# A change to a kernel

A Trainium2 kernel in Tile. Each change is traced through the code before it is run; then its result is given, and at the end why.

## The inputs

From the reference program:

~~~python
D_MODEL = 2048
BATCH = 1
SEQ = 256
DEPTH = 2
N_MIXERS = 2
BLOCK = 128
NEG_INF = -1e30
RMS_EPS = 1e-6
FOX_HEAD_DIM = 64
FOX_HEADS = D_MODEL // FOX_HEAD_DIM
FOX_WIDTH = FOX_HEADS * FOX_HEAD_DIM
FOX_IN = 4 * FOX_WIDTH + FOX_HEADS
SWA_HEAD_DIM = 64
SWA_Q_HEADS = D_MODEL // SWA_HEAD_DIM
SWA_KV_HEADS = SWA_Q_HEADS // 8
SWA_GROUP = SWA_Q_HEADS // SWA_KV_HEADS
SWA_WINDOW = 128
SWA_WIDTH = SWA_Q_HEADS * SWA_HEAD_DIM
SWA_KV_WIDTH = SWA_KV_HEADS * SWA_HEAD_DIM
SWA_IN = 2 * SWA_WIDTH + 2 * SWA_KV_WIDTH
ROPE_THETA = 500000.0
ROT_DIM = SWA_HEAD_DIM // 4
N_FOX_LAYERS = (DEPTH + 1) // 2
N_SWA_LAYERS = DEPTH // 2
kernel_name = "fox_swa_sink_interleaved_gated_hybrid"
_drawn_inputs = setup_inputs
def setup_inputs(seed: int = 0) -> dict:
    key = jax.random.key(seed)
    ks = jax.random.split(key, 10)
    x = jax.random.normal(ks[0], (BATCH, SEQ, D_MODEL), jnp.float32)
    norm_g = 1.0 + 0.02 * jax.random.normal(ks[1], (DEPTH, D_MODEL), jnp.float32)
    fox_w_in = jax.random.normal(ks[2], (N_FOX_LAYERS, D_MODEL, FOX_IN), jnp.float32) * D_MODEL ** -0.5
    fox_b_f = (jnp.linspace(1.0, 6.0, FOX_HEADS, dtype=jnp.float32)[None, :]
               + 0.1 * jax.random.normal(ks[3], (N_FOX_LAYERS, FOX_HEADS), jnp.float32))
    fox_w_out = jax.random.normal(ks[4], (N_FOX_LAYERS, FOX_WIDTH, D_MODEL), jnp.float32) * FOX_WIDTH ** -0.5
    swa_w_in = jax.random.normal(ks[5], (N_SWA_LAYERS, D_MODEL, SWA_IN), jnp.float32) * D_MODEL ** -0.5
    swa_sinks = 0.5 * jax.random.normal(ks[6], (N_SWA_LAYERS, SWA_Q_HEADS), jnp.float32)
    swa_w_out = jax.random.normal(ks[7], (N_SWA_LAYERS, SWA_WIDTH, D_MODEL), jnp.float32) * SWA_WIDTH ** -0.5
    final_g = 1.0 + 0.02 * jax.random.normal(ks[8], (D_MODEL,), jnp.float32)
    return {"x": x, "norm_g": norm_g, "fox_w_in": fox_w_in, "fox_b_f": fox_b_f,
            "fox_w_out": fox_w_out, "swa_w_in": swa_w_in, "swa_sinks": swa_sinks,
            "swa_w_out": swa_w_out, "final_g": final_g}
def setup_inputs(seed=0):
    import zlib
    import numpy as np
    out = dict(_drawn_inputs(seed))
    spreads = {}
    factors = {'norm_g': 6.62, 'swa_sinks': 60.662, 'final_g': 8.166}
    for name, (base, spread) in spreads.items():
        noise = np.random.default_rng([zlib.crc32(name.encode()), seed]).standard_normal(out[name].shape)
        drawn = base * np.exp(spread * noise) if base else spread * noise
        out[name] = __import__('jax').numpy.asarray(drawn.astype(out[name].dtype))
    for name, factor in factors.items():
        out[name] = (out[name] * factor).astype(out[name].dtype)
    return out
~~~

## The kernel

This version passes the check below.

~~~python
from contextlib import ExitStack
import numpy as np
import concourse.bass as bass
import concourse.tile as tile
from concourse import mybir
from concourse.masks import make_identity
from concourse._compat import with_exitstack
F32 = mybir.dt.float32
F32R = mybir.dt.float32r
AF = mybir.ActivationFunctionType
ALU = mybir.AluOpType
AX = mybir.AxisListType
P = 128
S = 256
D = 2048
KT = D // P
H = 32
HD = 64
KVH = 4
ROT = 16
EPS = 1e-6
HP = 200
WARM = 9
V_PARTS = (1, 1, 2, 3, 3, 3, 3)
QK_PARTS = (1, 1, 2, 4, 4, 4)
NORM0 = 82
ROWS0 = 10
FORGET = 6
FORGOT = 20
BIAS = 14
SCALE_DUE = 8
FOX_DUE = ((16, 34, 80), (32, 58, 106))
FOX_FIRST = ((46, 66, 90), (62, 82, 106))
FOX_LAST = ((14, 32, 80), (34, 72, 86))
SWA_DUE = ((16, 40, 52), (44, 64, 74))
SWA_LAST = ((26, 45, 56), (30, 56, 68))
WBUFS = 5
LOOK = WBUFS - 2
NEG = -1e30
LOWEST = -3.4e38
SCALE = HD ** -0.5
@with_exitstack
def trunk(
    ctx: ExitStack,
    tc: tile.TileContext,
    xt_d: bass.AP,
    xtok_d: bass.AP,
    g_d: bass.AP,
    bf_d: bass.AP,
    vf_d: bass.AP,
    fox_in_d: bass.AP,
    fox_out_d: bass.AP,
    swa_in_d: bass.AP,
    swa_out_d: bass.AP,
    sink_d: bass.AP,
    rope_d: bass.AP,
    tail_g_d: bass.AP,
    out_d: bass.AP,
    tail_d: bass.AP,
):
    nc = tc.nc
    def mm(*args, **kw):
        tc.keep_in_program_order(nc.tensor.matmul(*args, **kw))
    def transpose(out, in_, ident):
        tc.keep_in_program_order(nc.tensor.transpose(out, in_, ident))
    cpool = ctx.enter_context(tc.tile_pool(name="const", bufs=1))
    g_sb = cpool.tile([P, 3, KT], F32, name="g_sb")
    nc.scalar.dma_start(out=g_sb, in_=g_d)
    big = ctx.enter_context(tc.tile_pool(name="big", bufs=1))
    wpool = ctx.enter_context(tc.tile_pool(name="weights", bufs=WBUFS))
    work = ctx.enter_context(tc.tile_pool(name="work", bufs=2))
    dram = ctx.enter_context(tc.tile_pool(name="dram", bufs=1, space=bass.MemoryType.DRAM))
    ps_acc = ctx.enter_context(tc.tile_pool(name="ps_acc", bufs=4, space=bass.MemoryType.PSUM))
    ps_s = ctx.enter_context(tc.tile_pool(name="ps_s", bufs=2, space=bass.MemoryType.PSUM))
    ps_t = ctx.enter_context(tc.tile_pool(name="ps_t", bufs=1, space=bass.MemoryType.PSUM))
    ps_y = ctx.enter_context(tc.tile_pool(name="ps_y", bufs=1, space=bass.MemoryType.PSUM))
    xs = big.tile([P, KT, 2, S], F32R, name="xs")
    ys = big.tile([P, KT, 2, S], F32R, name="ys")
    xT = big.tile([P, KT, S], F32, name="xT")
    nc.scalar.dma_start(out=xT[:, 1:2, :], in_=xt_d[:, 1:2, :])
    nc.scalar.preload_act_table_set("natural_log_exp_and_others")
    clock = [0]
    due = {}
    def after(steps, fn):
        due.setdefault(clock[0] + max(steps, 1), []).append(fn)
    def tick():
        clock[0] += 1
        for fn in due.pop(clock[0], ()):
            with tc.high_priority(HP):
                fn()
    bf_sb = cpool.tile([H, 1], F32, name="bf_sb")
    nc.gpsimd.dma_start(out=bf_sb, in_=bf_d)
    ones = cpool.tile([P, P], F32, name="ones")
    nc.vector.memset(ones, 1.0)
    warm = ps_s.tile([P, 512], F32, tag="S", name="warm")
    for _ in range(WARM):
        mm(warm[:, 0:P], ones, ones, start=True, stop=True)
    def fill_where_not(ap, pattern, base, mult):
        nc.gpsimd.affine_select(
            out=ap, in_=ap, compare_op=ALU.is_ge, fill=NEG, base=base,
            pattern=pattern, channel_multiplier=mult,
        )
    def inv_rms(sums, name, columns):
        ps = ps_s.tile([P, 512], F32, tag="S", name=f"ps_{name}")
        for i, a in enumerate(sums):
            mm(ps[:, 0:S], ones, a, start=i == 0, stop=i == len(sums) - 1)
        n = S
        if columns:
            n = S + 2
            for th in range(2):
                for i, a in enumerate(sums):
                    mm(
                        ps[:, S + th : S + th + 1], a[:, th * P : (th + 1) * P], ones[:, 0:1],
                        start=i == 0, stop=i == len(sums) - 1,
                    )
        v = cpool.tile([P, S + 2], F32, tag="rms_v", name=f"v_{name}")[:, 0:n]
        nc.vector.tensor_scalar(v, ps[:, 0:n], 1.0 / D, EPS, op0=ALU.mult, op1=ALU.add)
        r = cpool.tile([P, S + 2], F32, tag="rms_r", name=f"r_{name}", bufs=2)[:, 0:n]
        nc.scalar.activation(r, v, AF.Ln)
        nc.scalar.activation(r, r, AF.Exp, scale=-0.5)
        t = cpool.tile([P, S + 2], F32, tag="rms_t", name=f"t_{name}")[:, 0:n]
        nc.vector.scalar_tensor_tensor(out=t, in0=r, scalar=-0.5, in1=r, op0=ALU.mult, op1=ALU.mult)
        nc.vector.tensor_mul(t, t, v)
        nc.vector.scalar_tensor_tensor(out=r, in0=t, scalar=1.5, in1=r, op0=ALU.add, op1=ALU.mult)
        return r
    def split_x(kt, layer):
        g = g_sb[:, layer, kt : kt + 1]
        nc.scalar.activation(xs[:, kt, 0, :], xT[:, kt, :], AF.Copy, scale=g)
        nc.vector.scalar_tensor_tensor(
            out=xs[:, kt, 1, :], in0=xT[:, kt, :], scalar=g, in1=xs[:, kt, 0, :].bitcast(F32),
            op0=ALU.mult, op1=ALU.subtract,
        )
    class Unit:
        def __init__(self, pieces, kind, consume, n=256, acts=None, halves=True, early=False, acc=None):
            self.kind, self.consume, self.n, self.halves = kind, consume, n, halves
            self.early, self.acc = early, acc or (ps_acc, "acc")
            self.acts = xs if acts is None else acts
            self.parts, kt = [], 0
            for src, sizes in pieces:
                off = 0
                for s in sizes:
                    self.parts.append((src, off, sum(sizes), kt, s))
                    off += s
                    kt += s
            assert kt == KT
            self.ps = [None, None]
    loaded = {}
    STAGES = (("row", S, 4), ("pts", 3 * P, 4), ("gt", 2 * S, 3), ("st", 6 * P, 2))
    state = {"after_norm": []}
    def load(unit, p):
        src, off, total, kt0, s = unit.parts[p]
        n = unit.n
        if off == 0:
            for tag, size, bufs in STAGES:
                if unit.early and total * n <= size:
                    raw = work.tile([P, size], F32, tag=tag, name="wraw", bufs=bufs)
                    break
            else:
                raw = wpool.tile([P, 2048], F32, tag="wraw", name="wraw", bufs=3)
            raw = raw[:, 0 : total * n].rearrange("p (k n) -> p k n", n=n)
            nc.sync.dma_start(out=raw, in_=src)
            unit.raw = raw
        raw = unit.raw[:, off : off + s, :]
        w = wpool.tile([P, 2048], F32R, tag="w", name="w")
        w = w[:, 0 : 2 * s * n].rearrange("p (k h n) -> p k h n", h=2, n=n)
        state["split"] = nc.scalar.copy(w[:, :, 0, :], raw)
        nc.vector.tensor_tensor(
            out=w[:, :, 1, :], in0=raw, in1=w[:, :, 0, :].bitcast(F32), op=ALU.subtract
        )
        loaded[unit, p] = w
    def block(unit, p, c):
        _, _, _, kt0, s = unit.parts[p]
        w, a = loaded[unit, p], unit.acts
        if p == 0:
            pool, tag = unit.acc
            unit.ps[c] = pool.tile([P, 512], F32, tag=tag, name="acc")
        n = unit.n if unit.kind == "tok" else S
        both, ps = unit.ps[c], unit.ps[c][:, 0:n]
        cs = slice(c * P, (c + 1) * P)
        def operands(i):
            kt = kt0 + i
            if unit.kind == "tok":
                return a[:, kt, 0, cs], a[:, kt, 1, cs], w[:, i]
            return w[:, i, 0, cs], w[:, i, 1, cs], a[:, kt]
        first, last = kt0 == 0, kt0 + s == KT
        ops = [operands(i) for i in range(s)]
        if unit.halves:
            for i, (sh, _, mv) in enumerate(ops):
                mm(both, sh, mv.rearrange("p h n -> p (h n)"), start=first and i == 0, stop=False)
                if i % 2:
                    tick()
            if s % 2:
                tick()
            for i, (_, sl, mv) in enumerate(ops):
                mm(ps, sl, mv[:, 0, :], start=False, stop=last and i == s - 1)
                if i % 2:
                    tick()
        else:
            for i, (sh, sl, mv) in enumerate(ops):
                mm(ps, sh, mv[:, 0, :], start=first and i == 0, stop=False)
                mm(ps, sh, mv[:, 1, :], start=False, stop=False)
                mm(ps, sl, mv[:, 0, :], start=False, stop=last and i == s - 1)
                tick()
        if p == len(unit.parts) - 1:
            unit.consume(c, unit.ps[c])
    def low_half(ps):
        s = work.tile([P, S], F32, tag="row", name="half", bufs=4)
        nc.scalar.copy(s, ps[:, S : 2 * S])
        return s
    def whole(src, kind, consume, **kw):
        return Unit([(src[q], [4, 4]) for q in range(2)], kind, consume, **kw)
    def silu(z):
        e = work.tile([P, 2, S], F32, tag="gate_e", name="gate_e", bufs=1)[:, 0 : z.shape[1], :]
        nc.scalar.activation(e, z, AF.Abs)
        nc.scalar.activation(e, e, AF.Exp, scale=-1.0)
        nc.scalar.activation(e, e, AF.Ln, bias=1.0)
        nc.vector.scalar_tensor_tensor(
            out=e, in0=z, scalar=0.0, in1=e, op0=ALU.min, op1=ALU.subtract
        )
        nc.scalar.activation(e, e, AF.Exp)
        nc.vector.tensor_mul(z, z, e)
    def gate_consumer(get_r, group, singly=False):
        def consume(c, ps):
            if c == 0:
                group.gt = work.tile([P, 2, S], F32, tag="gt", name="gt", bufs=3)
                group.gates = [None, None]
            g = group.gt[:, c, :]
            nc.vector.tensor_add(g, ps[:, 0:S], low_half(ps))
            nc.vector.tensor_mul(g, g, get_r()[:, 0:S])
            if singly:
                silu(group.gt[:, c : c + 1, :])
                group.gates[c] = g
            elif c == 1:
                silu(group.gt)
                group.gates = [group.gt[:, j, :] for j in range(2)]
        return consume
    BLK = ((slice(0, P), 0), (slice(P, 3 * P), 1))
    def biased(pss, bias, scale):
        st = work.tile([P, 2, 3 * P], F32, tag="st", name="st")
        mx = work.tile([P, 2, 2], F32, tag="mx", name="mx")
        for hh in range(2):
            for rng, qb in BLK:
                nc.vector.tensor_tensor_reduce(
                    out=st[:, hh, rng], in0=pss[hh][:, rng], in1=bias(hh, rng), scale=scale,
                    scalar=LOWEST, op0=ALU.add, op1=ALU.max, accum_out=mx[:, qb, hh : hh + 1],
                )
        return st, mx
    def exps(st, nm):
        l = work.tile([P, 2, 2], F32, tag="l", name="l")
        for hh in range(2):
            for rng, qb in BLK:
                nc.scalar.activation(
                    st[:, hh, rng], st[:, hh, rng], AF.Exp,
                    bias=nm[:, qb, hh : hh + 1], accum_out=l[:, qb, hh : hh + 1],
                )
        return l
    def normalise(st, l):
        rl = work.tile([P, 2, 2], F32, tag="rl", name="rl")
        nc.vector.reciprocal(rl, l)
        for hh in range(2):
            for rng, qb in BLK:
                nc.vector.tensor_scalar_mul(st[:, hh, rng], st[:, hh, rng], rl[:, qb, hh : hh + 1])
    TOP, BOTTOM = slice(0, HD), slice(HD, P)
    def stack_q(t):
        q2 = work.tile([P, 2, S], F32R, tag="q2", name="q2")
        for hh, (w, other) in enumerate(((TOP, BOTTOM), (BOTTOM, TOP))):
            nc.scalar.copy(q2[w, hh, :], t[w, :])
            nc.vector.tensor_sub(q2[other, hh, :], t[w, :], q2[w, hh, :].bitcast(F32))
        return q2
    def score(pss, q2, kk):
        for rng, qb in BLK:
            keys = rng.stop - rng.start
            for hh in range(2):
                q = q2[:, hh, qb * P : (qb + 1) * P]
                for part in range(2):
                    mm(
                        pss[hh][:, rng], q, kk[hh][:, part, 0:keys],
                        start=part == 0, stop=part == 1,
                    )
    class Pair:
        def __init__(self, kt, scores, v_of, gate, prepare=None):
            self.kt, self.scores, self.v_of, self.gate = kt, scores, v_of, gate
            self.prepare = prepare
            self.pts = [None, None]
        def early(self):
            self.bias = self.prepare()
        def s(self):
            self.st = self.scores()
        def t(self, hh):
            pt = ps_t.tile([P, 512], F32, tag="T", name="pt")
            for b in range(3):
                transpose(pt[:, b * P : (b + 1) * P], self.st[:, hh, b * P : (b + 1) * P], ident)
            self.pts[hh] = work.tile([P, 3 * P], F32, tag="pts", name="pts", bufs=4)
            nc.scalar.copy(self.pts[hh], pt[:, 0 : 3 * P])
        def pv(self):
            psy = ps_y.tile([P, 512], F32, tag="Y", name="psy")
            for hh in range(2):
                o = psy[hh * HD : (hh + 1) * HD, :]
                mm(o[:, 0:S], self.v_of(0, hh), self.pts[hh][:, 0:S], start=True, stop=False)
                mm(o[:, P:S], self.v_of(1, hh), self.pts[hh][:, S : 3 * P], start=False, stop=True)
            yt = work.tile([P, S], F32, tag="row", name="yt", bufs=4)
            nc.vector.tensor_mul(yt, psy[:, 0:S], self.gate())
            nc.scalar.copy(ys[:, self.kt, 0, :], yt)
            nc.vector.tensor_sub(ys[:, self.kt, 1, :], yt, ys[:, self.kt, 0, :].bitcast(F32))
        def later(self, s, t, pv):
            if self.prepare is not None:
                after(s - BIAS, self.early)
            after(s, self.s)
            after(t, lambda: self.t(0))
            after(t + 4, lambda: self.t(1))
            after(pv, self.pv)
    fox_scope = tc.tile_pool(name="fox", bufs=2)
    fox = fox_scope.__enter__()
    r0 = lambda: state["r0"]
    negc_d = dram.tile([H, 3 * P], F32, name="negc_d")
    cq = fox.tile([P, 2, H], F32, name="cq", bufs=1)
    once = fox.tile([P, 2, 3 * P], F32, tag="bc", name="once").rearrange("p a b -> p (a b)")
    ones_row, z, a = (once[0:H, i * S : (i + 1) * S] for i in range(3))
    nc.gpsimd.memset(ones_row, 1.0)
    def forget(zt):
        pt = ps_t.tile([P, 512], F32, tag="T", name="pt_z")
        for th in range(2):
            transpose(pt[0:H, th * P : (th + 1) * P], zt[:, th, :], ident)
        nc.vector.tensor_scalar_add(z, pt[0:H, 0:S], bf_sb)
        nc.scalar.activation(a, z, AF.Abs)
        nc.scalar.activation(a, a, AF.Exp, scale=-1.0)
        nc.scalar.activation(a, a, AF.Ln, bias=1.0)
        nc.vector.scalar_tensor_tensor(out=z, in0=z, scalar=0.0, in1=a, op0=ALU.min, op1=ALU.subtract)
        c = fox.tile([H, S], F32, name="c", bufs=1)
        nc.vector.tensor_tensor_scan(c, ones_row, z, 0.0, op0=ALU.mult, op1=ALU.add)
        nc.vector.tensor_scalar_mul(a, c, -1.0)
        nc.gpsimd.dma_start(out=negc_d[:, 0:P], in_=a[:, 0:P])
        nc.gpsimd.dma_start(out=negc_d[:, P : 3 * P], in_=a)
        def back():
            pt = ps_t.tile([P, 512], F32, tag="T", name="pt_c")
            for th in range(2):
                transpose(pt[:, th * H : (th + 1) * H], c[:, th * P : (th + 1) * P], ident[0:H, 0:H])
            state["forgot"] = True
            nc.vector.tensor_copy(cq, pt[:, 0 : 2 * H].rearrange("p (t h) -> p t h", t=2))
        after(FORGOT, back)
    def scaled(out, ps, scale):
        nc.scalar.activation(out, ps[:, 0:256], AF.Copy, scale=scale)
        nc.vector.scalar_tensor_tensor(
            out=out, in0=ps[:, 256:512], scalar=scale, in1=out, op0=ALU.mult, op1=ALU.add
        )
    def when_normed(fn):
        if "r0" in state:
            fn()
        else:
            state["after_norm"].append(fn)
    class FoxGroup:
        def __init__(self, g):
            self.g = g
            self.qT, self.kT = [None, None], [None, None]
        def q(self, c, ps):
            t = fox.tile([P, S], F32, tag="q", name="q", bufs=2)
            nc.vector.tensor_add(t, ps[:, 0:S], low_half(ps))
            def rest():
                nc.vector.tensor_mul(t, t, state["r08"][:, 0:S])
                self.qT[c] = stack_q(t)
            when_normed(rest)
        def k(self, c, ps):
            t = fox.tile([P, S], F32, tag="k", name="k", bufs=2)
            nc.vector.tensor_add(t, ps[:, 0:S], low_half(ps))
            when_normed(lambda: self.k_rest(c, t))
        def k_rest(self, c, t):
            nc.vector.tensor_mul(t, t, r0()[:, 0:S])
            kk = fox.tile([P, 2, 2, S], F32R, tag="kk", name="kk", bufs=2)
            for hh, (w, other) in enumerate(((TOP, BOTTOM), (BOTTOM, TOP))):
                nc.scalar.copy(kk[w, hh, 0, :], t[w, :])
                nc.scalar.copy(kk[other, hh, 0, :], t[w, :])
                high = kk[w, hh, 0, :].bitcast(F32)
                nc.vector.tensor_sub(kk[w, hh, 1, :], t[w, :], high)
                nc.vector.tensor_sub(kk[other, hh, 1, :], t[w, :], high)
            self.kT[c] = kk
            if c == 0:
                p0, p1 = self.pair(0), self.pair(1)
                for pair, d in zip((p0, p1), {0: FOX_FIRST, 7: FOX_LAST}.get(self.g, FOX_DUE)):
                    pair.later(*d)
        def v(self, c, ps):
            if c == 0:
                self.vt = fox.tile([P, 2, 256], F32, tag="vg", name="vg")
                self.vg = [None, None]
            vg = self.vg[c] = self.vt[:, c, :]
            if self.g > 0:
                scaled(vg, ps, r0()[:, S + c : S + c + 1])
                return
            if c == 0:
                state["zt"] = fox.tile([P, 2, H], F32, name="zt", bufs=1)
            zt = state["zt"][:, c, :]
            nc.scalar.copy(vg, ps[:, 0:256])
            nc.scalar.copy(zt, ps[:, 256 : 256 + H])
            def rest():
                r = r0()[:, S + c : S + c + 1]
                nc.scalar.mul(zt, zt, r)
                nc.scalar.mul(vg, vg, r)
                if c == 1:
                    after(FORGET, lambda: forget(state["zt"]))
            when_normed(rest)
        def pair(self, j):
            h0 = 4 * self.g + 2 * j
            def bias():
                assert "forgot" in state
                bc = fox.tile([P, 2, 3 * P], F32, tag="bc", name="bc")
                nc.gpsimd.dma_start(out=bc, in_=negc_d[h0 : h0 + 2, :].partition_broadcast(P))
                nc.gpsimd.tensor_add(bc, bc, fmask.unsqueeze(1).to_broadcast([P, 2, 3 * P]))
                return bc
            def scores():
                pss = [ps_s.tile([P, 512], F32, tag="S", name="ps_s") for _ in range(2)]
                kk = self.kT[j]
                score(pss, self.qT[j], (kk[:, 0], kk[:, 1]))
                bc = made.bias
                st, mx = biased(pss, lambda hh, rng: bc[:, hh, rng], 1.0)
                c2 = cq[:, :, h0 : h0 + 2]
                nc.vector.tensor_add(mx, mx, c2)
                nc.vector.tensor_sub(mx, c2, mx)
                normalise(st, exps(st, mx))
                return st
            made = Pair(
                2 * self.g + j, scores,
                lambda b, hh: self.vg[b][:, (2 * j + hh) * HD : (2 * j + hh + 1) * HD],
                lambda: self.gates[j], bias,
            )
            return made
    def cut(source, sizes):
        ends = np.cumsum(sizes).tolist()
        return [(source(b - n, b), [n]) for b, n in zip(ends, sizes)]
    units = []
    for g in range(8):
        G = FoxGroup(g)
        if g == 0:
            uv = Unit(cut(lambda a, b: vf_d[:, a:b], V_PARTS), "tok", G.v, n=256 + H, halves=False, early=True)
            uq, uk = (
                Unit(
                    cut(lambda a, b, w=fox_in_d[i, 0]: w[a // 8][:, a % 8 : a % 8 + b - a], QK_PARTS),
                    "wgt", consume, early=True, acc=acc,
                )
                for i, consume, acc in ((0, G.q, None), (1, G.k, (ps_s, "S")))
            )
            units += [uv, uq, uk, whole(fox_in_d[3, g], "wgt", gate_consumer(r0, G))]
            continue
        uq = whole(fox_in_d[0, g], "wgt", G.q)
        uk = whole(fox_in_d[1, g], "wgt", G.k)
        ug = whole(fox_in_d[3, g], "wgt", gate_consumer(r0, G))
        uv = whole(fox_in_d[2, g], "tok", G.v)
        units += [uq, uk, ug, uv]
    def out_units(src, done):
        def consumer(u):
            def consume(c, ps):
                m = 2 * u + c
                nc.vector.tensor_add(xT[:, m, :], low_half(ps), xT[:, m, :])
                nc.vector.tensor_add(xT[:, m, :], ps[:, 0:S], xT[:, m, :])
                done(m)
            return consume
        first = [
            Unit(
                [(src[u, 0], [4, 4]), (src[u, 1][:, 0:4, :], [4]), (src[u, 1][:, 4:8, :], [4])],
                "wgt", consumer(u), acts=ys,
            )
            for u in range(2)
        ]
        return first + [whole(src[u], "wgt", consumer(u), acts=ys) for u in range(2, 8)]
    def square_into(sums, m):
        s = work.tile([P, S], F32, tag="row", name="sq", bufs=4)
        nc.scalar.activation(s, xT[:, m, :], AF.Square)
        if m == 0:
            acc = cpool.tile([P, S], F32, tag="ssq", name="acc", bufs=2)
            sums.append(acc)
            nc.gpsimd.tensor_copy(acc, s)
        else:
            nc.gpsimd.tensor_add(sums[0], sums[0], s)
    sums1, sums2 = [], []
    swa = None
    def to_layer1(m):
        split_x(m, 1)
        square_into(sums1, m)
        if m == KT - 1:
            def norm():
                nonlocal swa
                fox_scope.__exit__(None, None, None)
                swa = ctx.enter_context(tc.tile_pool(name="swa", bufs=2))
                state["r1"] = r = inv_rms(sums1, "n1", True)
                rope = swa.tile([P, 2, S], F32, name="rope_c", bufs=1)
                nc.sync.dma_start(out=rope, in_=rope_d)
                nc.vector.tensor_mul(rope, rope, r[:, 0:S].unsqueeze(1).to_broadcast([P, 2, S]))
                state["rr"] = rope
                after(20, tail_residual)
            after(10, norm)
    FM = KT - 2
    tail = {}
    def tail_residual():
        pt = ps_t.tile([P, 512], F32, tag="T", name="pt_r")
        for th in range(2):
            for j in range(2):
                o = (2 * th + j) * P
                transpose(pt[:, o : o + P], xT[:, FM + j, th * P : (th + 1) * P], ident)
        tail["x"] = swa.tile([P, 2, 2 * P], F32, name="tail_x", bufs=1)
        nc.scalar.copy(tail["x"], pt.rearrange("p (t f) -> p t f", t=2))
    def to_end(m):
        square_into(sums2, m)
        nc.scalar.mul(xT[:, m, :], xT[:, m, :], g_sb[:, 2, m : m + 1])
        if m == FM - 1:
            tail["g"] = work.tile([P, 2, S], F32, tag="gate_e", name="tail_g", bufs=1)[:, 0, :]
            nc.sync.dma_start(out=tail["g"], in_=tail_g_d.partition_broadcast(P))
            def columns():
                ps = ps_s.tile([P, 512], F32, tag="S", name="ps_cols")
                for th in range(2):
                    mm(
                        ps[:, th : th + 1], sums2[0][:, th * P : (th + 1) * P], ones[:, 0:1],
                        start=True, stop=True,
                    )
                tail["ss"] = work.tile([P, 2], F32, tag="mx", name="tail_ss")
                nc.vector.tensor_scalar(
                    tail["ss"], ps[:, 0:2], 1.0 / D, EPS, op0=ALU.mult, op1=ALU.add
                )
            after(16, columns)
    def finish(th, ps):
        t = slice(th * P, (th + 1) * P)
        x = tail["x"][:, th, :]
        nc.vector.tensor_add(x, ps[:, 0 : 2 * P], x)
        sq = work.tile([P, S], F32, tag="row", name="sq_t", bufs=4)
        ss, v, r, w = (work.tile([P, 1], F32, tag=f"tail{i}", name=f"tail{i}") for i in range(4))
        nc.scalar.activation(sq, x, AF.Square, accum_out=ss)
        nc.scalar.activation(r, ss, AF.Ln, scale=1.0 / D, bias=tail["ss"][:, th : th + 1])
        nc.scalar.activation(r, r, AF.Exp, scale=-0.5)
        nc.vector.tensor_scalar(
            v, ss, 1.0 / D, tail["ss"][:, th : th + 1], op0=ALU.mult, op1=ALU.add
        )
        diag = work.tile([P, S], F32, tag="row", name="diag", bufs=4)[:, 0:P]
        nc.vector.scalar_tensor_tensor(out=w, in0=r, scalar=-0.5, in1=r, op0=ALU.mult, op1=ALU.mult)
        nc.scalar.activation(diag, ident, AF.Copy, scale=r)
        nc.vector.tensor_scalar(w, w, v, 1.5, op0=ALU.mult, op1=ALU.add)
        nc.vector.tensor_scalar_mul(diag, diag, w)
        nc.vector.tensor_mul(r, r, w)
        def scale():
            rows = ps_s.tile([P, 512], F32, tag="S", name="rows")
            mm(rows[:, 0:P], ones, diag, start=True, stop=True)
            nc.vector.scalar_tensor_tensor(
                out=x, in0=x, scalar=r, in1=tail["g"], op0=ALU.mult, op1=ALU.mult
            )
            nc.scalar.dma_start(out=tail_d[th], in_=x)
            m0 = 0
            for i, n in enumerate((2, 4, 4, 2, 2)):
                for m in range(m0, m0 + n, 2):
                    nc.vector.tensor_mul(
                        xT[:, m : m + 2, t], xT[:, m : m + 2, t],
                        rows[:, 0:P].unsqueeze(1).to_broadcast([P, 2, P]),
                    )
                eng = (nc.sync, nc.scalar)[i % 2]
                eng.dma_start(out=out_d[th, :, m0 : m0 + n, :], in_=xT[:, m0 : m0 + n, t])
                m0 += n
        if th == 0:
            after(SCALE_DUE, scale)
        else:
            scale()
    fox_units = units
    first_out = out_units(fox_out_d, to_layer1)
    r1 = lambda: state["r1"]
    hr = ROT // 2
    PARTNER = [i ^ hr if i < ROT else i for i in range(32)]
    def rotate(ps, out):
        rr = state["rr"]
        t = swa.tile([P, S], F32, tag="rot_t", name="rot_t")
        nc.vector.tensor_add(t, ps[:, 0:S], low_half(ps))
        u = swa.tile([P, S], F32, tag="rot", name="rot")
        nc.vector.stream_shuffle(u, t, PARTNER)
        nc.vector.tensor_mul(t, t, rr[:, 0, :])
        nc.vector.tensor_mul(u, u, rr[:, 1, :])
        for o, w in out:
            nc.vector.tensor_add(o, t[w, :], u[w, :])
    def swa_k(c, ps):
        if c == 0:
            state["kk"] = swa.tile([P, KVH, 2, S], F32R, name="kk", bufs=1)
        kk = state["kk"][:, 2 * c : 2 * c + 2]
        ks = swa.tile([P, 2, S], F32, name="ks", bufs=1)
        rotate(ps, [(ks[TOP, 0, :], TOP), (ks[BOTTOM, 1, :], BOTTOM)])
        nc.scalar.copy(ks[BOTTOM, 0, :], ks[TOP, 0, :])
        nc.scalar.copy(ks[TOP, 1, :], ks[BOTTOM, 1, :])
        nc.scalar.copy(kk[:, :, 0, :], ks)
        nc.vector.tensor_sub(kk[:, :, 1, :], ks, kk[:, :, 0, :].bitcast(F32))
    def swa_v(c, ps):
        if c == 0:
            state["vs"] = swa.tile([P, 2, 256], F32, name="vs", bufs=1)
        scaled(state["vs"][:, c, :], ps, r1()[:, S + c : S + c + 1])
    class SwaGroup:
        def __init__(self, u):
            self.u = u
            self.qT = [None, None]
        def q(self, c, ps):
            t = swa.tile([P, S], F32, tag="qT", name="qT")
            rotate(ps, [(t, slice(0, P))])
            self.qT[c] = stack_q(t)
            if c == 0:
                p0, p1 = self.pair(0), self.pair(1)
                for pair, d in zip((p0, p1), SWA_LAST if self.u == 7 else SWA_DUE):
                    pair.later(*d)
        def pair(self, j):
            h0 = 4 * self.u + 2 * j
            kv = self.u // 2
            def scores():
                pss = [ps_s.tile([P, 512], F32, tag="S", name="ps_s2") for _ in range(2)]
                kk = state["kk"][:, kv]
                score(pss, self.qT[j], (kk, kk))
                st, mx = biased(pss, lambda hh, rng: smask[:, rng], SCALE)
                sk = sink[:, h0 : h0 + 2].unsqueeze(1).to_broadcast([P, 2, 2])
                nc.vector.tensor_tensor(out=mx, in0=mx, in1=sk, op=ALU.max)
                nc.vector.tensor_scalar_mul(mx, mx, -1.0)
                es = work.tile([P, 2, 2], F32, tag="es", name="es")
                nc.vector.tensor_add(es, mx, sk)
                nc.scalar.activation(es, es, AF.Exp)
                l = exps(st, mx)
                nc.vector.tensor_add(l, l, es)
                normalise(st, l)
                return st
            return Pair(
                2 * self.u + j, scores,
                lambda b, hh: state["vs"][:, b, kv * HD : (kv + 1) * HD],
                lambda: self.gates[j],
            )
    swa_units = [whole(swa_in_d[8], "wgt", swa_k), whole(swa_in_d[9], "tok", swa_v)]
    for u in range(8):
        G = SwaGroup(u)
        swa_units.append(whole(swa_in_d[u], "wgt", G.q))
        swa_units.append(whole(swa_in_d[10 + u], "wgt", gate_consumer(r1, G, u == 7)))
    last_out = out_units(swa_out_d, to_end)
    last_out[7] = whole(swa_out_d[7], "tok", finish, acts=ys, halves=False)
    XP = [(0,), (1,), (2, 3), (4, 5), (6, 7), (8, 9), (10, 11), (12, 13), (14, 15)]
    XF = [3, 6, 9, 9, 12, 13, 15, 16, 19]
    def load_x(q):
        kts = XP[q]
        nc.sync.dma_start(out=xT[:, kts[0] : kts[-1] + 1, :], in_=xt_d[:, kts[0] : kts[-1] + 1, :])
    ss0 = cpool.tile([P, 2, 4], F32, name="ss0")
    def square_x(th, j):
        t = work.tile([P, 2 * S], F32, tag="gt", name="xtok", bufs=3)
        nc.sync.dma_start(out=t, in_=xtok_d[th, :, j * 512 : (j + 1) * 512])
        nc.scalar.activation(t, t, AF.Square, accum_out=ss0[:, th, j : j + 1])
    def norm0():
        v, r, w = (work.tile([P, 2], F32, tag=f"n0{i}", name=f"n0{i}", bufs=1) for i in range(3))
        nc.vector.tensor_reduce(out=v, in_=ss0, op=ALU.add, axis=AX.X)
        nc.vector.tensor_scalar(v, v, 1.0 / D, EPS, op0=ALU.mult, op1=ALU.add)
        nc.scalar.activation(r, v, AF.Ln)
        nc.scalar.activation(r, r, AF.Exp, scale=-0.5)
        nc.vector.scalar_tensor_tensor(out=w, in0=r, scalar=-0.5, in1=r, op0=ALU.mult, op1=ALU.mult)
        nc.vector.tensor_mul(w, w, v)
        rows = cpool.tile([P, S + 2], F32, tag="rms_r", name="r_n0", bufs=2)
        r1 = rows[:, S : S + 2]
        nc.vector.scalar_tensor_tensor(out=r1, in0=w, scalar=1.5, in1=r, op0=ALU.add, op1=ALU.mult)
        diag = work.tile([P, S], F32, tag="row", name="diag0", bufs=4)
        for th in range(2):
            nc.vector.tensor_scalar_mul(diag[:, th * P : (th + 1) * P], ident, r1[:, th : th + 1])
        def along_rows():
            ps = ps_t.tile([P, 512], F32, tag="T", name="ps_n0")
            mm(ps[:, 0:S], ones, diag, start=True, stop=True)
            nc.scalar.copy(rows[:, 0:S], ps[:, 0:S])
            r08 = cpool.tile([P, S], F32, name="r08")
            nc.vector.tensor_scalar_mul(r08, ps[:, 0:S], SCALE)
            state["r0"], state["r08"] = rows, r08
            for fn in state["after_norm"]:
                fn()
        after(ROWS0, along_rows)
    def in_turn(units):
        return [(u, p) for u in units for p in range(len(u.parts))]
    def out_stream(units):
        a, b = units[0:2]
        early = [(a, 0), (a, 1), (a, 2), (b, 0), (b, 1), (b, 2), (a, 3), (b, 3)]
        return early + in_turn(units[2:])
    v0, q0, k0 = fox_units[0:3]
    start = [(u, p) for p in range(3) for u in (v0, q0, k0)]
    start += [(q0, 3), (k0, 3), (v0, 3), (v0, 4), (q0, 4), (k0, 4), (v0, 5), (v0, 6), (q0, 5), (k0, 5)]
    stream = (
        start + in_turn(fox_units[3:]) + out_stream(first_out) + in_turn(swa_units) + out_stream(last_out)
    )
    fetched = [0]
    def fetch(upto):
        while fetched[0] < min(upto, len(stream)):
            load(*stream[fetched[0]])
            fetched[0] += 1
    after(NORM0, norm0)
    for q in range(len(XP)):
        if q != 1:
            load_x(q)
        for k in XP[q]:
            split_x(k, 0)
        fetch(XF[q])
    for th in range(2):
        for j in range(4):
            square_x(th, j)
    ident = cpool.tile([P, P], F32, name="ident")
    make_identity(nc, ident)
    fmask = cpool.tile([P, 3 * P], F32, name="fmask")
    nc.gpsimd.memset(fmask, 0.0)
    fill_where_not(fmask[:, 0:P], [[-1, P]], 0, 1)
    fill_where_not(fmask[:, 2 * P : 3 * P], [[-1, P]], 0, 1)
    smask = cpool.tile([P, 3 * P], F32, name="smask")
    nc.gpsimd.tensor_copy(smask, fmask)
    fill_where_not(smask[:, P : 2 * P], [[1, P]], -1, -1)
    sink = cpool.tile([P, H], F32, name="sink")
    nc.gpsimd.dma_start(out=sink, in_=sink_d.partition_broadcast(P))
    prev = None
    for i, (u, p) in enumerate(stream):
        fetch(i + 1 + LOOK)
        if u is last_out[7]:
            if p == 0:
                block(*prev, 1)
            block(u, p, 0)
            continue
        block(u, p, 0)
        if prev is not None:
            block(*prev, 1)
        prev = (u, p)
    for p in range(len(last_out[7].parts)):
        block(last_out[7], p, 1)
def _units(w, n, per):
    k, cols = w.shape
    w = w.reshape(k // P // per, per, P, cols // n, n)
    return np.ascontiguousarray(w.transpose(3, 0, 2, 1, 4))
def _rope():
    half = ROT // 2
    inv = (np.float32(500000.0) ** (-np.arange(half, dtype=np.float32) / np.float32(half))).astype(np.float32)
    ang = inv[:, None] * np.arange(S, dtype=np.float32)[None, :]
    cos, sin = np.cos(ang), np.sin(ang)
    t = np.zeros((2, 2, HD, S), np.float32)
    t[0] = 1.0
    t[0, :, :half], t[0, :, half:ROT] = cos, cos
    t[1, :, :half], t[1, :, half:ROT] = -sin, sin
    return np.ascontiguousarray(t.reshape(2, P, S).transpose(1, 0, 2))
def _layout(x, norm_g, fox_w_in, fox_b_f, fox_w_out, swa_w_in, swa_sinks, swa_w_out, final_g):
    c = np.ascontiguousarray
    x, norm_g, final_g = np.asarray(x), np.asarray(norm_g), np.asarray(final_g)
    win, wout = np.asarray(fox_w_in)[0], np.asarray(fox_w_out)[0]
    sin, sout = np.asarray(swa_w_in)[0], np.asarray(swa_w_out)[0]
    xt = x[0].T.reshape(KT, P, S).transpose(1, 0, 2)
    g = np.concatenate([norm_g, final_g[None]], 0).reshape(3, KT, P).transpose(2, 0, 1)
    fox = _units(win[:, : 4 * D], 256, 8)
    vf = np.concatenate([win[:, 2 * D : 2 * D + 256], win[:, 4 * D :]], 1).reshape(KT, P, 256 + H)
    return {
        "xt": c(xt),
        "xtok": c(x[0].reshape(2, P, D)),
        "g": c(g),
        "bf": c(np.asarray(fox_b_f).reshape(H, 1)),
        "vf": c(vf.transpose(1, 0, 2)),
        "fox_in": fox.reshape(4, 8, *fox.shape[1:]),
        "fox_out": _units(wout, 256, 8),
        "swa_in": _units(sin, 256, 8),
        "swa_out": _units(sout, 256, 8),
        "sink": c(np.asarray(swa_sinks)[0]),
        "rope": _rope(),
        "tail_g": c(final_g[-2 * P :]),
    }
def kernel(**inputs):
    import concourse.bacc as _bacc
    import concourse.tile as _tile
    from concourse import mybir as _mybir
    from concourse.bass_utils import run_bass_kernel_spmd as _run
    nc = _bacc.Bacc("TRN2", target_bir_lowering=False, num_devices=1)
    arrays, args = {}, []
    for name, a in _layout(**inputs).items():
        arrays[f"in_{name}_dram"] = a
        args.append(nc.dram_tensor(f"in_{name}_dram", a.shape, _mybir.dt.from_np(a.dtype), kind="ExternalInput").ap())
    for i, shape in enumerate(((2, P, KT - 2, P), (2, P, 2 * P))):
        args.append(nc.dram_tensor(f"out_{i}_dram", shape, F32, kind="ExternalOutput").ap())
    with _tile.TileContext(nc) as tc:
        trunk(tc, *args)
    r = _run(nc, [arrays], core_ids=[0])
    a, b = (np.asarray(r.results[0][f"out_{i}_dram"]) for i in range(2))
    a = a.transpose(0, 3, 2, 1).reshape(S, D - 2 * P)
    return np.concatenate([a, b.reshape(S, 2 * P)], 1)[None]
~~~

## The check

Each version is built for the chip and then run in the instruction-level simulator with its race detector on. The run must end, and the outputs must be finite and agree with the reference within bounds. A version can fail by a data race, a semaphore race, a deadlock, NaN or inf, wrong values, a read of memory that it has not written, or a refusal by the build. The simulator fills memory that was never written with NaN and refuses most reads of bytes that still belong to an earlier tile. Tile gives a tile its slot at its first write; tiles of one tag take their slots in the order in which the code first writes them, while other ready work may be reordered; a deadlock over slots is found when the kernel is built. The race detector takes semaphore waits and drains, with what follows from them, as order. Queue order serves between TensorE's matmuls and transposes, except in the row-tile case below; on another engine it does not order a compute instruction's write after an earlier compute instruction's read, whatever the distance. It also counts as data races, when nothing orders them, two engines on one PSUM bank and 32-partition quadrant, reads included; two matmuls from different row tiles of one tiling mode into one bank and quadrant; and two Pool instructions in which different Q7 cores both read or both write the same 16 partitions, the cores being counted from each operand's start partition. A wait on an engine's compute instruction covers its earlier compute instructions. Most reads of SBUF or PSUM bytes last written under another tensor's name are refused, padding included.

## Change 1, to the kernel above

~~~diff
--- before.py
+++ after.py
@@ -24,7 +24,7 @@
 V_PARTS = (1, 1, 2, 3, 3, 3, 3)
 QK_PARTS = (1, 1, 2, 4, 4, 4)
 NORM0 = 82
-ROWS0 = 10
+SQ_LAG = 3
 FORGET = 6
 FORGOT = 20
 BIAS = 14
@@ -44,7 +44,6 @@
     ctx: ExitStack,
     tc: tile.TileContext,
     xt_d: bass.AP,
-    xtok_d: bass.AP,
     g_d: bass.AP,
     bf_d: bass.AP,
     vf_d: bass.AP,
@@ -100,8 +99,7 @@
             out=ap, in_=ap, compare_op=ALU.is_ge, fill=NEG, base=base,
             pattern=pattern, channel_multiplier=mult,
         )
-    def inv_rms(sums, name, columns):
-        ps = ps_s.tile([P, 512], F32, tag="S", name=f"ps_{name}")
+    def inv_rms(sums, name, columns, ps):
         for i, a in enumerate(sums):
             mm(ps[:, 0:S], ones, a, start=i == 0, stop=i == len(sums) - 1)
         n = S
@@ -479,7 +477,9 @@
                 nonlocal swa
                 fox_scope.__exit__(None, None, None)
                 swa = ctx.enter_context(tc.tile_pool(name="swa", bufs=2))
-                state["r1"] = r = inv_rms(sums1, "n1", True)
+                state["r1"] = r = inv_rms(
+                    sums1, "n1", True, ps_s.tile([P, 512], F32, tag="S", name="ps_n1")
+                )
                 rope = swa.tile([P, 2, S], F32, name="rope_c", bufs=1)
                 nc.sync.dma_start(out=rope, in_=rope_d)
                 nc.vector.tensor_mul(rope, rope, r[:, 0:S].unsqueeze(1).to_broadcast([P, 2, S]))
@@ -629,35 +629,26 @@
     def load_x(q):
         kts = XP[q]
         nc.sync.dma_start(out=xT[:, kts[0] : kts[-1] + 1, :], in_=xt_d[:, kts[0] : kts[-1] + 1, :])
-    ss0 = cpool.tile([P, 2, 4], F32, name="ss0")
-    def square_x(th, j):
-        t = work.tile([P, 2 * S], F32, tag="gt", name="xtok", bufs=3)
-        nc.sync.dma_start(out=t, in_=xtok_d[th, :, j * 512 : (j + 1) * 512])
-        nc.scalar.activation(t, t, AF.Square, accum_out=ss0[:, th, j : j + 1])
+    ssq0 = work.tile([P, 2, S], F32, tag="gate_e", name="ssq0", bufs=1)
+    def square_x(j):
+        x2 = xT[:, 2 * j : 2 * j + 2, :]
+        if j == 0:
+            nc.scalar.activation(ssq0, x2, AF.Square)
+            return
+        sq = work.tile([P, 2, S], F32, tag="gt", name="sq", bufs=3)
+        nc.scalar.activation(sq, x2, AF.Square)
+        nc.vector.tensor_add(ssq0, ssq0, sq)
+        if j == 7:
+            nc.vector.tensor_add(ssq0[:, 0, :], ssq0[:, 0, :], ssq0[:, 1, :])
     def norm0():
-        v, r, w = (work.tile([P, 2], F32, tag=f"n0{i}", name=f"n0{i}", bufs=1) for i in range(3))
-        nc.vector.tensor_reduce(out=v, in_=ss0, op=ALU.add, axis=AX.X)
-        nc.vector.tensor_scalar(v, v, 1.0 / D, EPS, op0=ALU.mult, op1=ALU.add)
-        nc.scalar.activation(r, v, AF.Ln)
-        nc.scalar.activation(r, r, AF.Exp, scale=-0.5)
-        nc.vector.scalar_tensor_tensor(out=w, in0=r, scalar=-0.5, in1=r, op0=ALU.mult, op1=ALU.mult)
-        nc.vector.tensor_mul(w, w, v)
-        rows = cpool.tile([P, S + 2], F32, tag="rms_r", name="r_n0", bufs=2)
-        r1 = rows[:, S : S + 2]
-        nc.vector.scalar_tensor_tensor(out=r1, in0=w, scalar=1.5, in1=r, op0=ALU.add, op1=ALU.mult)
-        diag = work.tile([P, S], F32, tag="row", name="diag0", bufs=4)
-        for th in range(2):
-            nc.vector.tensor_scalar_mul(diag[:, th * P : (th + 1) * P], ident, r1[:, th : th + 1])
-        def along_rows():
-            ps = ps_t.tile([P, 512], F32, tag="T", name="ps_n0")
-            mm(ps[:, 0:S], ones, diag, start=True, stop=True)
-            nc.scalar.copy(rows[:, 0:S], ps[:, 0:S])
-            r08 = cpool.tile([P, S], F32, name="r08")
-            nc.vector.tensor_scalar_mul(r08, ps[:, 0:S], SCALE)
-            state["r0"], state["r08"] = rows, r08
-            for fn in state["after_norm"]:
-                fn()
-        after(ROWS0, along_rows)
+        state["r0"] = r = inv_rms(
+            [ssq0[:, 0, :]], "n0", True, ps_t.tile([P, 512], F32, tag="T", name="ps_n0")
+        )
+        r08 = cpool.tile([P, S], F32, name="r08")
+        nc.vector.tensor_scalar_mul(r08, r[:, 0:S], SCALE)
+        state["r08"] = r08
+        for fn in state["after_norm"]:
+            fn()
     def in_turn(units):
         return [(u, p) for u in units for p in range(len(u.parts))]
     def out_stream(units):
@@ -682,9 +673,10 @@
         for k in XP[q]:
             split_x(k, 0)
         fetch(XF[q])
-    for th in range(2):
-        for j in range(4):
-            square_x(th, j)
+        if q >= SQ_LAG:
+            square_x(q - SQ_LAG)
+    for j in range(len(XP) - SQ_LAG, 8):
+        square_x(j)
     ident = cpool.tile([P, P], F32, name="ident")
     make_identity(nc, ident)
     fmask = cpool.tile([P, 3 * P], F32, name="fmask")
@@ -735,7 +727,6 @@
     vf = np.concatenate([win[:, 2 * D : 2 * D + 256], win[:, 4 * D :]], 1).reshape(KT, P, 256 + H)
     return {
         "xt": c(xt),
-        "xtok": c(x[0].reshape(2, P, D)),
         "g": c(g),
         "bf": c(np.asarray(fox_b_f).reshape(H, 1)),
         "vf": c(vf.transpose(1, 0, 2)),
~~~

### Trace

1. Hunks in order.
 (a) `ROWS0` leaves, `SQ_LAG = 3` arrives.
 (b) `xtok_d` leaves the signature of `trunk`.
 (c) `inv_rms` takes `ps` from its caller.
 (d) The `n1` call passes a tile of tag `S`.
 (e) `ss0`, the `xtok` loads and the old `square_x` give way to `ssq0` (tag `gate_e`, bufs 1) and `sq` (tag `gt`, bufs 3).
 (f) `norm0` now calls `inv_rms` on a tile of tag `T`. The `diag0` row, the `n00` to `n02` tiles and `along_rows` go.
 (g) `square_x` moves into the load loop.
 (h) `xtok` leaves `_layout`.

2. Arguments. `_layout` now yields xt, g, bf, vf, fox_in, fox_out, swa_in, swa_out, sink, rope, tail_g, then the two outputs. `trunk` takes xt_d, g_d, bf_d, vf_d and so on, out_d, tail_d, in the same order. `ROWS0` had its only use in the removed `after(ROWS0, along_rows)`. The callers of `inv_rms` are `n1` and `n0`, and both pass four arguments. Names agree.

3. Coverage of the squares. In the loop q=3 gives `square_x(0)`, q=4 gives j=1, and q=8 gives j=5. The tail loop `range(len(XP) - SQ_LAG, 8)` is range(6, 8), so j=6 and 7. Each j takes columns 2j and 2j+1, 16 in all. Are they loaded first? j=0 needs columns 0 and 1: column 0 by `load_x(0)`, column 1 by the early scalar DMA. j=1 at q=4 needs 2 and 3, loaded at q=2. j=5 at q=8 needs 10 and 11, `XP[6]`. j=7 needs 14 and 15, `XP[8]`, loaded in the last trip. All reads follow their writes, and the later in-place updates of `xT` come through `out_units`, far behind.

4. Is `ssq0` fully written? `nc.scalar.activation(ssq0, x2, AF.Square)` writes [P, 2, 256], all of it. Later trips add `sq`, whole too. At j=7 half 1 is added into half 0, with the output exactly on its first input. `ssq0[:, 0, :]` then holds, per partition, the sum over 16 column blocks. The operands are F32 SBUF on ACT and DVE, so no rule is touched.

5. Slots of `gt`. Which early loads use this tag? Parts with `total * n` above 384 and at most 512: only the q and k parts of size 2, n=256, stream indices 7 and 8. The v parts of size 2 are 576 and go to `st`; those of size 3 are 864 and go to `wpool`. `XF[2]` is 9, so both come at q=2. First-write order is wraw(7), wraw(8), sq1 to sq7, then the gates. sq1 takes the third slot. sq2 needs a slot released: sq1's, which waits only for its add into `ssq0`, or that of wraw(7), whose split writes w number 7; with five `w` slots this one needs w number 2 released by matmuls of index 2. Do those matmuls need a square? The first PE instruction to read `ssq0` comes at tick 82, so the chain runs one way and no slot cycle exists.

6. Slot of `gate_e`, one buffer. `ssq0` is held until the matmuls of `inv_rms`. Could a `silu` come first in the code? Ticks must be counted. Each block ticks s times (s=1: 1; s=2: 2; s=4: 4; v: s). Cumulative s at indices 14 to 19 is 34, 37, 40, 44, 48, 52. Block (i, 0) ends at cum(i)+cum(i−2), block (i, 1) at cum(i+1)+cum(i). The group 0 gate is indices 19 to 22, so its c=1 block ends at 68+64=132. `norm0` is at 82, so `silu` follows. The slot is free by then.

7. The timing of group 0. v ends (index 16) at 40+34=74 for c=0 and 44+40=84 for c=1. q (index 17) ends at 81 and 92. k (index 18) ends at 88 and 100. At 82 `after_norm` holds v c=0 and q c=0; the rest run at once when consumed. Does `assert "forgot" in state` still hold? v c=1 at 84 sets `forget` for 90, and that sets `back` for 110. k c=0 at 88 sets `early` of pair 0 for 88+46−14=120. 110 precedes 120, so the assertion holds. Both `zt` columns are scaled (82, 84) before 90.

8. The other dates of that group. Scores of pair 0 at 134 need `qT[0]` (82) and `kT[0]` (88), those of pair 1 at 150 need `qT[1]` (92) and `kT[1]` (100). pv at 178 needs gates of 132. Group 1's first `q2` is at block (26, 0), 80+72=152, after pair 0's scores at 134 have been written. Pair 1's `bc` at 136 takes the slot of `once`, whose uses ended with `forget`. Group 1's k c=0 is at 96+88=184, so its first scores are at 200, when both old `st` tiles (last transposes 158 and 174) are done with. The shift does not cross any date.

9. PSUM. At 82 the k accumulators of group 0 hold both `S` slots until 88 and 100, so a tile of tag `S` there would block PE order. Hunk (f) instead uses `ps_t`, tag `T`, one slot. Earlier users of `T`? None before 82; the next is `pt_z` at 90, which waits for the DVE read of `ps[:, 0:n]`. The matmuls are column ranges 0:256, 256 and 257 of one bank, each `start=True, stop=True` with one entry in `sums`. The PSUM page says a `first_mm` clears bits, not data, over the bank, and none of the three groups is left open. So the 258 columns read are all written, and only by PE before DVE.

10. Values. `ones` times `ssq0[:, 0, :]` puts each token's sum of squares on every partition; column S+th gives `a[:, th half].T @ ones`, one token per partition. Then sum/D+EPS, exp(−0.5 ln v), and one Newton step r(1.5−0.5 r²v). `r0()[:, S + c : S + c + 1]` reads the same layout as the old `r1` columns. `r08` is r[:, 0:S] times SCALE. The mean is the same mathematical quantity as before.

11. Tag reuse in `const`. `rms_v` and `rms_t` had one user, now two: n0, then n1. Is the n1 DVE write ordered after the n0 reads by ACT (`Ln`) and DVE? Tile tracks the release. Besides, n1's first write waits for PE work whose inputs come through group 0's scaled outputs. `rms_r` has bufs=2, so r_n0 and r_n1 each have a slot. Space falls: `ss0` and the `n0` tiles vanish, and the new tiles use existing tags of equal size.

12. Removed pieces. `diag0` had a slot of `row`, which now has fewer users. `ident` is no longer needed by `norm0`. The inner `r1` that hid the outer name is gone, harmlessly. The semaphore waits are Tile's own; none was written by hand.

13. Weighing. The riskiest new access is `ssq0` in the single `gate_e` slot read by the tick-82 matmuls; it closes through `after(NORM0, norm0)` against the first `silu` at 132. Next is the forget order, 110 against 120. No fault was met; the forecast is a pass, with residual doubt about scheduling details not printed.

Verdict before the run: it passes the check (chance of passing: 90 in 100).

### Result

The version passed the check. It also gave the right result on a Trainium2 chip.

## Why change 1 passed

A near version deadlocked:

~~~text
DeadlockException: Deadlock detected!
Tile ps_n0_504 (needed by I-505, InstMatmult from kernel.py::62) is waiting for a slot of tag 'S' of pool 'ps_s' (bufs=2); all of that tag's slots are held by acc_299, acc_308.
Tile w_539 (needed by I-540, InstTensorCopy from kernel.py::165) is waiting for a slot of tag 'w' (without tag= or offset=, a tile's tag is its name) of pool 'weights' (bufs=5); all of that tag's slots are held by w_245, w_250, w_255, w_461, w_486.
[cut]
~~~

From that version to this one:

~~~diff
--- before.py
+++ after.py
@@ -100,6 +100,5 @@
             pattern=pattern, channel_multiplier=mult,
         )
-    def inv_rms(sums, name, columns):
-        ps = ps_s.tile([P, 512], F32, tag="S", name=f"ps_{name}")
+    def inv_rms(sums, name, columns, ps):
         for i, a in enumerate(sums):
             mm(ps[:, 0:S], ones, a, start=i == 0, stop=i == len(sums) - 1)
@@ -479,5 +478,7 @@
                 fox_scope.__exit__(None, None, None)
                 swa = ctx.enter_context(tc.tile_pool(name="swa", bufs=2))
-                state["r1"] = r = inv_rms(sums1, "n1", True)
+                state["r1"] = r = inv_rms(
+                    sums1, "n1", True, ps_s.tile([P, 512], F32, tag="S", name="ps_n1")
+                )
                 rope = swa.tile([P, 2, S], F32, name="rope_c", bufs=1)
                 nc.sync.dma_start(out=rope, in_=rope_d)
@@ -641,5 +642,7 @@
             nc.vector.tensor_add(ssq0[:, 0, :], ssq0[:, 0, :], ssq0[:, 1, :])
     def norm0():
-        state["r0"] = r = inv_rms([ssq0[:, 0, :]], "n0", True)
+        state["r0"] = r = inv_rms(
+            [ssq0[:, 0, :]], "n0", True, ps_t.tile([P, 512], F32, tag="T", name="ps_n0")
+        )
         r08 = cpool.tile([P, S], F32, name="r08")
         nc.vector.tensor_scalar_mul(r08, r[:, 0:S], SCALE)
~~~

The squares' sum is finished off at tick 82, while the first k unit still holds both slots of tag `S`: its `Unit` is built with `acc=(ps_s, "S")`, and its two accumulators are consumed only at ticks 88 and 100. `ps_n0` therefore has to sit elsewhere, and `ps_t.tile([P, 512], F32, tag="T", name="ps_n0")` puts it in a bank that nothing has used before that tick.

The near version took `ps_n0` inside `inv_rms` from `ps_s`. The message names `ps_n0_504` waiting for tag `S`, with both slots held by `acc_299` and `acc_308`; by the code only the k unit gives tiles called `acc` that tag. Every matmul goes through `tc.keep_in_program_order`, so I-505 waits for a slot that frees only after k matmuls placed behind it. The second line, `w_539` waiting with all five `w` slots held, is likely the consequence: the matmuls that would release weights stand behind I-505.

The deciding rule comes from code and message: an in-order matmul must not wait for a slot whose release needs a later matmul. The earlier passing kernel obeyed it too, since `along_rows` used `ps_t`. The `n1` call may keep tag `S`, because the k unit's accumulators are long consumed by then.

The trace in hindsight. The forecast was right. Step 9 decided it: at 82 the k accumulators hold both `S` slots "until 88 and 100", so a tile there "would block PE order", and tag `T` has no user until `pt_z` at 90. The near version's message shows that very block. The tick counts of steps 6 to 8 (132, 110 against 120, 152, 200) and the load order in step 3 recount correctly.



The pass settles the doubt of step 13 about scheduling details not printed, for the build; the right result on the chip was seen separately. Step 11's "Tile tracks the release" rests on the stated behaviour of the tool, not on a printed line.

To carry over. When a reduction through the matmul engine is moved into a stretch where accumulators are still open, check that its PSUM tag has a slot whose release needs no matmul placed later in the kept program order.
